# A change to a kernel

A Trainium2 kernel in raw Bass. Each change is traced through the code before it is run; then its result is given, and at the end why.

## The inputs

From the reference program:

~~~python
D_MODEL = 1024
BATCH = 1
SEQ = 512
DEPTH = 2
CTX_LEN = 256
GRID_W = 64
HA = 8
DH_A = 64
DV_A = 2 * DH_A
D_A = HA * DV_A
ROPE_BASE = 10000.0
Q_BLOCK = 128
F_GROUPS = 4
F_GROUP_W = 128
D_F = F_GROUPS * F_GROUP_W
HC = 8
HS_C = 64
D_C = HC * HS_C
LORA_W = 64
LORA_A = 64
LORA_G = 128
D_CS = 2 * D_C + 2 * LORA_W + 2 * LORA_A
D_CO = D_C + LORA_G
N_BRANCH = 3
D_FF = 2816
CONV_W = 3
LN_EPS = 1e-5
GN_EPS = HS_C * 1e-5
HEAD_NORM_EPS = 1e-5
IN_GROUPS = (('q', HA * 2 * DH_A), ('k', HA * 2 * DH_A), ('v', D_A), ('f', D_F),
             ('cs', D_CS), ('co', D_CO), ('gate', N_BRANCH * D_MODEL))
D_IN = 2 * HA * 2 * DH_A + D_A + D_F + D_CS + D_CO + N_BRANCH * D_MODEL
kernel_name = 'hybrid_diffattn_fnet_rwkv7_prefix_block'
_drawn_inputs = setup_inputs
def setup_inputs(seed: int = 0) -> dict:
    key = jax.random.key(seed)
    ks = iter(jax.random.split(key, 40))
    f32 = jnp.float32
    L, D = DEPTH, D_MODEL
    beta = (8.0 * DEPTH) ** -0.25
    def nrm(shape, scale):
        return scale * jax.random.normal(next(ks), shape, f32)
    def unif(shape, lo, hi):
        return jax.random.uniform(next(ks), shape, f32, lo, hi)
    return {
        'x': nrm((BATCH, SEQ, D), 1.0),
        'c': nrm((BATCH, D), 1.0),
        'ctx': nrm((BATCH, CTX_LEN, D), 1.0),
        'c_ctx': nrm((D,), 1.0),
        'ada_w': nrm((L, D, 6 * D), 0.5 * D ** -0.5),
        'ada_b': nrm((L, 6 * D), 0.01),
        'w_in': nrm((L, D, D_IN), D ** -0.5),
        'lam_qk': nrm((L, 4, DH_A), 0.1),
        'subln_g': 1.0 + nrm((L, DV_A), 0.02),
        'tshift_mu': unif((L, 2, D_CS + D_CO), 0.0, 0.5),
        'rw_w0': unif((L, 2, D_C), -5.0, 0.0),
        'rw_w2': nrm((L, 2, LORA_W, D_C), 0.5 * LORA_W ** -0.5),
        'rw_a0': nrm((L, 2, D_C), 0.5),
        'rw_a2': nrm((L, 2, LORA_A, D_C), 0.5 * LORA_A ** -0.5),
        'rw_g2': nrm((L, LORA_G, D_C), LORA_G ** -0.5),
        'rw_kk': 1.0 + nrm((L, D_C), 0.1),
        'rw_ka': 1.0 + nrm((L, D_C), 0.1),
        'rw_rk': nrm((L, HC, HS_C), 0.1),
        'rw_lnw': 1.0 + nrm((L, D_C), 0.02),
        'rw_lnb': nrm((L, D_C), 0.02),
        'w_pa': nrm((L, D_A, D), D_A ** -0.5),
        'w_pf': nrm((L, D_F, D), D_F ** -0.5),
        'w_pc': nrm((L, D_C, D), D_C ** -0.5),
        'w_o': nrm((L, D, D), beta * D ** -0.5),
        'ln1_g': 1.0 + nrm((L, D), 0.02),
        'ln1_b': nrm((L, D), 0.02),
        'ffn_up': nrm((L, D, 2 * D_FF), D ** -0.5),
        'ffn_conv': nrm((L, CONV_W, D_FF), CONV_W ** -0.5),
        'ffn_conv_b': nrm((L, D_FF), 0.02),
        'ffn_down': nrm((L, D_FF, D), beta * D_FF ** -0.5),
        'ln2_g': 1.0 + nrm((L, D), 0.02),
        'ln2_b': nrm((L, D), 0.02),
    }
def setup_inputs(seed=0):
    import zlib
    import numpy as np
    out = dict(_drawn_inputs(seed))
    spreads = {}
    factors = {'ctx': 3.386,
     'ada_b': 8.0,
     'lam_qk': 8.0,
     'subln_g': 43.045,
     'rw_w2': 8.0,
     'rw_a0': 6.398,
     'rw_a2': 7.756,
     'rw_kk': 8.0,
     'rw_ka': 6.442,
     'rw_rk': 3.454,
     'rw_lnw': 64.0,
     'rw_lnb': 52.939,
     'ffn_conv_b': 21.412}
    for name, (base, spread) in spreads.items():
        noise = np.random.default_rng([zlib.crc32(name.encode()), seed]).standard_normal(out[name].shape)
        drawn = base * np.exp(spread * noise) if base else spread * noise
        out[name] = __import__('jax').numpy.asarray(drawn.astype(out[name].dtype))
    for name, factor in factors.items():
        out[name] = (out[name] * factor).astype(out[name].dtype)
    return out
~~~

## The kernel

This version passes the check below. Parts that the changes do not touch are left out, as marked.

~~~python
import math
from contextlib import ExitStack, contextmanager
import numpy as np
import concourse.bass as bass
from concourse import mybir
F32 = mybir.dt.float32
I32 = mybir.dt.int32
F32R = mybir.dt.float32r
ALU = mybir.AluOpType
ACT = mybir.ActivationFunctionType
AX = mybir.AxisListType
P = 128
D_MODEL, SEQ, CTX_LEN, DEPTH, GRID_W = 1024, 512, 256, 2, 64
TOK = SEQ + CTX_LEN
# ... lines 15 to 22 left out
CTILES = D_C // P
# ... lines 24 to 35 left out
C = 64
GCOL = CTILES * P
# ... lines 38 to 43 left out
LEVELS = (1, 2, 4, 8, 16, 32)
(M_ID, M_LO, M_UP, M_LOI, M_UPI, M_LO1, M_UP1) = range(7)
def tables():
# ... lines 47 to 58 left out
    lv = [low(b) for b in LEVELS[1:]] + [low(b).T for b in LEVELS[1:]]
# ... lines 60 to 76 left out
        both = np.stack([np.cos(at) * s, -np.sin(at) * s])
# ... lines 78 to 82 left out
    def sem(name):
        if name not in sems:
            sems[name] = nc.alloc_semaphore(nc.get_next_instruction_name() + "_" + name)
        return sems[name]
# ... lines 87 to 91 left out
def bc(ap, n, axis=1):
    v = ap.unsqueeze(axis)
    shape = list(v.shape)
    shape[axis] = n
    return v.to_broadcast(shape)
def program(nc, A, out):
    with ExitStack() as top:
        def sb(scope, name, shape, dt=F32):
            return scope.enter_context(nc.sbuf_tensor(nc.get_next_instruction_name() + "_" + name, shape, dt))
        ps = top.enter_context(nc.psum_tensor("ps", [P, 4096], F32))
        bank = lambda b, n=512, o=0: ps[:, b * 512 + o:b * 512 + o + n]
# ... lines 103 to 151 left out
        def ada_add(dve, sem, u, l, m, b):
# ... lines 153 to 156 left out
            dve.tensor_tensor(o, i, bc(bias, 2, 3), ALU.add).then_inc(sem("ada_add"), 1)
# ... lines 158 to 161 left out
        with ExitStack() as sc, stage(nc) as (block, sem):
            rows = [sb(sc, f"rows{i}", [P, P]) for i in range(2 * DEPTH)]
# ... lines 164 to 206 left out
            def _(pe):
                pe.wait_ge(sem("rows_in"), 16 * len(row_src))
                pe.wait_ge(sem("const_in"), 48)
                for i, src in enumerate(rows):
                    n = (PA, PB)[i % 2]["end"]
                    pe.transpose(bank(i, n), src[0:n, :], ident[0:n, 0:n]).then_inc(sem("columns"), 1)
# ... lines 213 to 220 left out
            def _(dve):
# ... lines 222 to 226 left out
                for i in range(2 * DEPTH):
                    dst, n = (pa, pb)[i % 2][i // 2], (PA, PB)[i % 2]["end"]
                    dve.wait_ge(sem("columns"), i + 1)
                    dve.tensor_copy(dst[:, :], bank(i, n)).then_inc(sem("dve"), 1)
# ... lines 231 to 255 left out
        def split_hi(act, sem, rings, n, kt=KT):
# ... lines 257 to 260 left out
            act.activation(rings[1][:, n % n_split, 0:kt, :], rings[0][:, n % n_raw, 0:kt, :], ACT.Copy).then_inc(sem("w_hi"), 1)
        def split_lo(eng, sem, rings, n, kt=KT):
# ... lines 263 to 343 left out
        def rwkv_inputs(l, h, rings, last):
# ... lines 345 to 349 left out
            with ExitStack() as s2, stage(nc) as (block, sem):
# ... lines 351 to 355 left out
                lo = sb(s2, "lora_out", [P, 2, 2, TOK])
# ... lines 357 to 364 left out
                side = ps[:, 2048:2048 + TOK]
# ... lines 366 to 374 left out
                def _(sp):
# ... lines 376 to 381 left out
                    def store_lora(m):
                        sp.wait_ge(sem("lora"), 2 * m + 2)
                        sp.dma_start(sg_d[:, m // 4, :, m % 4, :], lo[:, m % 2, :, :]).then_inc(sem(f"lo_out{m % 2}"), 16)
# ... lines 385 to 425 left out
                def _(pe):
                    def beside(p):
# ... lines 428 to 486 left out
                def _(act):
                    def beside(p):
# ... lines 489 to 498 left out
                        if SUMS.get(p) == CTILES - 1:
                            act.wait_ge(sem("kk_ss"), 1)
                            act.activation(inv[:, :], side[0:HC, :], ACT.Sqrt).then_inc(sem("norm"), 1)
# ... lines 502 to 530 left out
                def _(dve):
                    def normed(t):
                        dve.wait_ge(sem("spread"), t + 1)
                        dve.scalar_tensor_tensor(kk[:, t, :], kf[:, t, :], col("kk", t), side, ALU.mult, ALU.mult).then_inc(sem("kk_done"), 1)
# ... lines 535 to 563 left out
        def rwkv_scan(l, s2, h, rings, o_w, last):
            G = [P, GCOL]
            two = lambda name: [sb(s2, f"{name}{d}", G) for d in range(2)]
            masks = sb(s2, "masks", [P, 7, C])
            lvm = sb(s2, "lvmasks", [P, 10, C], I32)
            reset = sb(s2, "reset", [P, GCOL])
# ... lines 570 to 573 left out
            Kttm, NAT, T, TT, Y, MT = ([spare[:, (2 * i + d) * GCOL:(2 * i + d + 1) * GCOL] for d in range(2)] for i in range(6))
            MV, U, W2s = Y, T, NAT
            sg, Lr, EN, a, Bh, Bp = (two(n) for n in ("sg", "Lr", "EN", "a", "Bh", "Bp"))
# ... lines 577 to 582 left out
            kd, Kt, rk = kI, kkI, a
            raw = lambda s: rings[0][:, (s + o_w) % 3]
            hi, lo = (lambda s, i=i: rings[i][:, (s + o_w) % 2] for i in (1, 2))
# ... lines 586 to 601 left out
            pieces = [(s, w) for s, (_, _, widths) in enumerate(slots) for w in widths]
            ends = [sum(p <= s for p, _ in pieces) for s in range(len(slots))]
            parts = []
            for i, (s, w) in enumerate(pieces):
                parts += [(i, s, w, range(0, 4)), (i, s, w, range(4, 8))] if w == BOTH[0] else [(i, s, w, range(8))]
            points = ["prod0", "turn0", "prod1", "turn1"] + [f"{k}{n}" for n in range(5) for k in ("Y", "off", "offT")]
            points += ["W1", "W2", "U0", "S0", "U1", "S1", "end"]
            wanted = ["prod0", "prod1", "W1", "W2", "U0", "S0", "U1", "S1"] + [f"Y{n}" for n in range(5)] + [f"offT{n}" for n in range(5)]
# ... lines 610 to 612 left out
            span, first = {("first", 0): (0, n_first)}, n_first
            for g in range(N_G):
                for p in points:
                    n = wanted[:share[g]].count(p)
                    span[p, g] = (first, first + n)
                    first += n
            assert first == len(parts)
            slot_group = [min(g for g in range(N_G) if span["end", g][1] >= [n for n, q in enumerate(parts) if q[1] == s][-1] + 1)
                          for s in range(len(slots))]
            turned = [s for s, (j, _, _) in enumerate(slots) if J_Q <= j < N_PROJ]
            paired = lambda w: w.rearrange("p k (c a w r) -> p (k c) w a r", c=2, a=2, w=2)
# ... lines 624 to 629 stand in the diff
            side = lambda ap, n_lv, odd: ap.rearrange("p (n w b) -> p n w b", w=2, b=LEVELS[n_lv + 1])[:, :, odd, :]
            state_of = lambda g, q: S[(2 * g + q) % 3]
            with stage(nc) as (block, sem):
                @block.sync
                def _(sp):
                    def load(s):
                        c = slots[s][1]
                        if s >= 5:
                            sp.wait_ge(sem("w_lo"), s - 4)
                        sp.dma_start(raw(s), w_src[:, :, c:c + P]).then_inc(sem(f"w_in{s % 3}"), 16)
                    def inputs(g):
                        for d in range(2):
                            r = slice(at[g][d], at[g][d] + P)
# ... lines 643 to 667 left out
                    sp.dma_start(lvm[:, :, :], A["lvmasks"]).then_inc(sem("const"), 16)
                    inputs(0)
                    sp.dma_start(rope[:, :, :], A["rope"]).then_inc(sem("rope"), 16)
                    def put_rotated(s):
                        sp.wait_ge(sem("rot"), turned.index(s) + 1)
                        sp.dma_start(rot_d[slots[s][0] - J_Q], rs[turned.index(s) % 2][:, :]).then_inc(sem("rot_out"), 16)
                    g_now, n_in = 0, 0
                    for s, (j, _, widths) in enumerate(slots):
# ... lines 676 to 702 left out
                def _(pool):
                    def split(s):
                        pool.wait_ge(sem("w_hi"), s - 1)
                        if s in turned:
                            for v in range(2):
                                m = pool.tensor_tensor(halves(lo(s))[:, :, v], paired(raw(s))[:, :, v],
                                                       halves(hi(s))[:, :, v].bitcast(F32), ALU.subtract)
                            m.then_inc(sem("w_lo"), 1)
                        else:
                            pool.tensor_tensor(lo(s), raw(s), hi(s).bitcast(F32), ALU.subtract).then_inc(sem("w_lo"), 1)
                    def rotate(s):
                        n = turned.index(s)
# ... lines 715 to 731 left out
                def _(pe):
                    def fill(point, g):
                        for i, s, (c0, n_c), ks in parts[span[point, g][0]:span[point, g][1]]:
                            if ks[0] == 0:
                                if s >= 2:
                                    pe.wait_ge(sem("w_lo"), s - 1)
                                if i >= 2:
                                    pe.wait_ge(sem("result"), i - 1)
                                    if pieces[i - 2][0] in turned:
                                        pe.wait_ge(sem("shifted"), turned.index(pieces[i - 2][0]) + 1)
                            whi, wlo = hi(s), lo(s)
                            for k in ks:
                                for v, (w, hv) in enumerate(((whi, h[0]), (whi, h[1]), (wlo, h[0]))):
                                    m = pe.matmul(bank(6 + i % 2, n_c), w[:, k, :], hv[:, k, c0:c0 + n_c],
# ... lines 746 to 748 left out
                    fill("first", 0)
                    for g in range(N_G):
                        want_y, R = want[g], rI[g % 2]
                        for d in range(2):
                            pe.wait_ge(sem("fm"), before(n_fm, g, d) + n_fm[g])
                            if d:
                                pe.wait_ge(sem("tm"), 8 * g + 4)
                            elif g:
                                pe.wait_ge(sem("S"), 2 * g)
# ... lines 758 to 773 stand in the diff
                            if d:
                                pe.wait_ge(sem("prod"), before(n_pr, g, d))
                            if want_y:
                                product(4, 0, EN[d], R[d])
                            product(4, 256, Bh[d], Kt[d])
                            fill(f"prod{d}", g)
                            pe.wait_ge(sem(f"v{d}"), 16 * (g + 1))
                            pe.wait_ge(sem("prod"), before(n_pr, g, d) + n_pr[g])
                            for b, src in ((0, Kt[d]), (1, Bp[d]), (2, Lr[d]), (3, vI[d])):
                                for t in range(CTILES):
                                    m = pe.transpose(bank(b, P, t * P), src[:, t * P:(t + 1) * P], ident[:, :])
                                m.then_inc(sem("tmm"), 1)
                            fill(f"turn{d}", g)
                        def diag(b, stat, mov, name):
                            for hh, t in HT:
                                for i in range(2):
                                    c0 = hc(hh, t)
# ... lines 791 to 831 stand in the diff
                            for hh, t in HT:
                                for i in range(2):
                                    m = pe.matmul(ps[rows(i), d * 512 + hc(hh, t):d * 512 + hc(hh, t) + C],
                                                  MT[d][rows(i), hc(hh, t):hc(hh, t) + C],
                                                  Vtm[d][rows(i), tc(t, hh):tc(t, hh) + C], start=True, stop=True)
                            m.then_inc(sem("MVmm"), 1)
                        for d in range(2):
                            pe.wait_ge(sem(f"T{d}"), 6 * g + 6)
                        for d in range(2):
                            if d:
                                pe.wait_ge(sem("W1"), 2 * g + d)
                            for t in range(CTILES):
                                for i in range(2):
                                    for hh in range(2):
                                        m = pe.matmul(ps[rows(hh), (2 + i) * 512 + t * C:(2 + i) * 512 + (t + 1) * C],
                                                      Kttm[d][rows(i), tc(t, hh):tc(t, hh) + C],
                                                      TT[d][rows(i), hc(hh, t):hc(hh, t) + C], start=True, stop=True)
# ... lines 849 to 851 left out
                        for d in range(2):
                            pe.wait_ge(sem("MV"), 2 * g + d + 1)
                            diag(4 + d, TT[d], MV[d], "W2mm")
                        fill("W2", g)
                        for q in range(2):
# ... lines 857 to 862 left out
                            pe.wait_ge(sem("S"), 2 * g + q) if g or q else None
                            for t in range(CTILES):
                                for d in range(2):
                                    i = chunk_of(d, q)
                                    for hh in range(2):
                                        m = pe.matmul(ps[rows(i), hh * 512 + t * C:hh * 512 + (t + 1) * C],
                                                      W1T[d][rows(hh), tc(t, i):tc(t, i) + C],
                                                      S_q[rows(hh), (d * CTILES + t) * C:(d * CTILES + t + 1) * C], start=True, stop=True)
                            m.then_inc(sem("Umm"), 1)
                            state = lambda d, hh, t: ps[rows(hh), (2 + d) * 512 + t * C:(2 + d) * 512 + (t + 1) * C]
                            for t in range(CTILES):
                                for d in range(2):
                                    i = chunk_of(d, q)
                                    for hh in range(2):
                                        pe.matmul(state(d, hh, t), Ktm[d][rows(i), tc(t, hh):tc(t, hh) + C],
                                                  Vtm[d][rows(i), tc(t, hh):tc(t, hh) + C], start=t == 0, stop=False,
# ... lines 879 to 881 left out
                            for t in range(CTILES):
                                for d in range(2):
                                    i = chunk_of(d, q)
                                    for hh in range(2):
                                        m = pe.matmul(state(d, hh, t), Btm[d][rows(i), tc(t, hh):tc(t, hh) + C],
                                                      U[q][rows(i), hc(hh, t):hc(hh, t) + C], start=False, stop=True,
# ... lines 888 to 891 left out
                        if want_y:
                            for d in range(2):
                                for t in range(CTILES):
                                    for i in range(2):
                                        q = chunk_of(d, i)
                                        for hh in range(2):
                                            m = pe.matmul(ps[rows(hh), (4 + d) * 512 + tc(t, i):(4 + d) * 512 + tc(t, i) + C],
                                                          state_of(g, q)[rows(hh), (d * CTILES + t) * C:(d * CTILES + t + 1) * C],
# ... lines 900 to 902 left out
                            for d in range(2):
                                if d:
                                    pe.wait_ge(sem("S"), 2 * g + 2)
                                out = lambda i, hh, t: ps[rows(hh), (2 * d + i) * 512 + t * C:(2 * d + i) * 512 + (t + 1) * C]
                                for t in range(CTILES):
                                    for i in range(2):
                                        for hh in range(2):
                                            c0 = hc(hh, t)
                                            pe.matmul(out(i, hh, t), Vtm[d][rows(i), tc(t, hh):tc(t, hh) + C], QK[d][rows(i), c0:c0 + C],
                                                      start=t == 0, stop=False, skip_group_check=True)
                                for t in range(CTILES):
                                    for i in range(2):
                                        q = chunk_of(d, i)
                                        for hh in range(2):
                                            c0 = hc(hh, t)
                                            m = pe.matmul(out(i, hh, t), U[q][rows(i), c0:c0 + C], QB[d][rows(i), c0:c0 + C],
# ... lines 919 to 924 left out
                def _(act):
                    def copy_pieces(g, *points):
                        for p in points:
                            for i, s, (c0, n_c), ks in parts[span[p, g][0]:span[p, g][1]]:
                                if ks[-1] == KT - 1:
                                    if s >= 2:
                                        act.wait_ge(sem(f"stored{s % 2}"), 16 * (s // 2))
                                    if s - 2 in turned:
                                        act.wait_ge(sem("rot"), turned.index(s - 2) + 1)
                                    act.wait_ge(sem("piece"), i + 1)
                                    act.activation(res[:, s % 2, c0:c0 + n_c], bank(6 + i % 2, n_c), ACT.Copy,
                                                   scale=DH_A ** -0.5 if J_Q <= slots[s][0] < J_K else 1.0).then_inc(sem("result"), 1)
                                    if s in turned and c0 == 0:
                                        n = turned.index(s)
                                        if n >= 2:
                                            act.wait_ge(sem("rot_out"), 16 * (n - 1))
                                        for b in range(4):
                                            m = act.activation(rs[n % 2][32 * b:32 * b + 32, :], ps[32 * (b ^ 1):32 * (b ^ 1) + 32, (6 + i % 2) * 512:(7 + i % 2) * 512],
                                                               ACT.Copy, scale=DH_A ** -0.5 if slots[s][0] < J_K else 1.0)
                                        m.then_inc(sem("shifted"), 1)
                                    if i + 1 == ends[s] and s + 2 < len(slots):
# ... lines 946 to 948 left out
                                        if s + 2 in turned:
                                            for v in range(2):
                                                m = act.activation(halves(w_out)[:, :, v], paired(w_in)[:, :, v], ACT.Copy)
                                        else:
                                            m = act.activation(w_out, w_in, ACT.Copy)
# ... lines 954 to 970 left out
                    copy_pieces(0, "first")
                    for g in range(N_G):
                        for d in range(2):
                            for n_tm, (b, dst) in enumerate(((0, Kttm), (1, Btm), (2, Ktm), (3, Vtm))):
                                act.wait_ge(sem("tmm"), 8 * g + 4 * d + n_tm + 1)
                                act.activation(dst[d][:, :], bank(b), ACT.Copy).then_inc(sem("tm"), 1)
                            copy_pieces(g, f"prod{d}", f"turn{d}")
                        for n_lv in range(5):
                            for d in range(2):
# ... lines 980 to 986 stand in the diff
                        for d in range(2):
                            act.wait_ge(sem("MVmm"), 2 * g + d + 1)
                            act.activation(MV[d][:, :], bank(d), ACT.Copy).then_inc(sem("MV"), 1)
                        copy_pieces(g, "W1")
                        for d in range(2):
                            act.wait_ge(sem("W2mm"), 2 * g + d + 1)
                            for q in range(2):
                                r = rows(chunk_of(d, q))
                                act.activation(W2s[q][r, :], ps[r, (4 + d) * 512:(5 + d) * 512], ACT.Copy).then_inc(sem("W2"), 1)
# ... lines 996 to 998 left out
                        if want[g]:
                            for d in range(2):
# ... lines 1001 to 1003 left out
                                act.activation(yo[d][:, :], bank(4 + d), ACT.Copy).then_inc(sem("YR"), 1)
                        copy_pieces(g, "S1", "end")
                @block.vector
                def _(dve):
                    def sums(g, d):
                        n = 2 * g + d
                        rev = slice(None, None, -1) if d else slice(None)
# ... lines 1011 to 1023 left out
                        dve.scalar_tensor_tensor(g3(Bp[d][:, :]), g3(a[d][:, :]), -1.0, bc(pa[l][:, PA["ka"]:PA["ka"] + 4], P, 2),
# ... lines 1025 to 1030 left out
                    def scaled(g, d):
# ... lines 1032 to 1034 left out
                        dve.tensor_tensor(Kt[d][:, :], kkI[d][:, :], Lx[:, :], ALU.mult).then_inc(sem("fm"), 1)
                        dve.wait_ge(sem("exp"), 4 * n + 2)
                        dve.tensor_tensor(Bh[d][:, :], a[d][:, :], EN[d][:, :], ALU.mult).then_inc(sem("fm"), 1)
# ... lines 1038 to 1049 left out
                    dve.memset(reset[:, :], 1.0).then_inc(sem("one"), 1)
                    dve.wait_ge(sem("one"), 1)
                    dve.memset(g8(reset[:, :])[:, :, 0:1], 0.0).then_inc(sem("one"), 1)
                    dve.wait_ge(sem("one"), 2)
# ... lines 1054 to 1057 left out
                    for g in range(N_G):
                        want_y = want[g]
                        for d in range(2):
                            pv = lambda b, o: ps[:, b * 512:(b + 2) * 512].rearrange("p (h c) -> p h c", h=2)[:, :, o:o + 256]\
# ... lines 1062 to 1068 left out
                            dve.tensor_tensor(o4(NAT[d][:, :]), pv(0, 0), mk(strict), ALU.mult).then_inc(sem("prod"), 1)
                            dve.tensor_tensor(o4(T[d][:, :]), pv(0, 256), mk(lo1), ALU.mult).then_inc(sem("prod"), 1)
                            dve.wait_ge(sem("pmm"), n_p + (4 if want_y else 3))
                            dve.tensor_tensor(o4(MT[d][:, :]), pv(2, 0), mk(strict), ALU.mult).then_inc(sem("prod"), 1)
                            if want_y:
                                dve.tensor_tensor(o4(QB[d][:, :]), pv(2, 256), mk(incl), ALU.mult).then_inc(sem("prod"), 1)
                                dve.wait_ge(sem("pmm"), n_p + n_pr[g])
                                dve.tensor_tensor(o4(QK[d][:, :]), pv(4, 0), mk(incl), ALU.mult).then_inc(sem("prod"), 1)
                            dve.wait_ge(sem("pmm"), n_p + n_pr[g])
                            dve.tensor_tensor(o4(TT[d][:, :]), pv(4, 256), mk(up1), ALU.mult).then_inc(sem("prod"), 1)
                            m8 = lambda m: masks[:, m, :].unsqueeze(1).to_broadcast([P, 8, C])
                            dve.wait_ge(sem("prod"), n_p + n_pr[g])
                            dve.tensor_tensor(g8(T[d][:, :]), g8(T[d][:, :]), m8(M_ID), ALU.add)
                            dve.tensor_tensor(g8(TT[d][:, :]), g8(TT[d][:, :]), m8(M_ID), ALU.add).then_inc(sem(f"T{d}"), 1)
                        for n_lv in range(5):
                            for d in range(2):
                                lo, up = (n_lv, 5 + n_lv) if d == 0 else (5 + n_lv, n_lv)
                                b = LEVELS[n_lv + 1]
                                s8 = lambda ap, odd: ap.rearrange("p (g n w b) -> p g n w b", g=8, w=2, b=b)[:, :, :, odd, :]
# ... lines 1088 to 1096 stand in the diff
                                elif n_lv == 3:
                                    scaled(g + 1, 0)
                                elif n_lv == 4:
                                    sums(g + 1, 1)
                        for d in range(2):
                            dve.wait_ge(sem("W1mm"), 2 * g + d + 1)
                            dve.tensor_copy(W1T[d][:, :].rearrange("p (t i c) -> p i t c", t=CTILES, i=2),
                                            ps[:, 1024:2048].rearrange("p (i c) -> p i c", i=2)[:, :, 0:256]
                                            .rearrange("p i (t c) -> p i t c", t=CTILES)).then_inc(sem("W1"), 1)
                        half = lambda b: ps[:, b * 512:(b + 2) * 512].rearrange("p (b c) -> p b c", b=2)[:, :, 0:256]
                        for q in range(2):
                            S_q, S_n = state_of(g, q), state_of(g, q + 1)
                            if q:
                                dve.wait_ge(sem("S"), 2 * g + q)
# ... lines 1111 to 1115 left out
                                    dve.wait_ge(sem("S"), 2 * g)
                            if g and want[g - 1]:
                                dve.wait_ge(sem("YRmm"), y_before(g))
                            dve.tensor_tensor(S_n[:, :].rearrange("p (g v) -> p g v", v=C),
                                              S_q[:, :].rearrange("p (g v) -> p g v", v=C),
                                              bc(PC[:, g % 2, q].rearrange("p d t -> p (d t)"), C, 2), ALU.mult).then_inc(sem("SP"), 1)
# ... lines 1122 to 1129 left out
                            dve.tensor_tensor(s_n, s_n, half(2), ALU.add).then_inc(sem("S"), 1)
# ... lines 1131 to 1138 left out
        def attention(l, oq, sm, ss, rings, last):
# ... lines 1140 to 1144 left out
            score = lambda n, c, w, o=0: ps[:, ((2 * n + c) % 3) * 1024 + o:((2 * n + c) % 3) * 1024 + o + w]
            aT_ps = lambda a, b: ps[:, 3072 + a:3072 + b]
            o_ps = bank(7, P, 384)
            n_keys = lambda u: TOK if u < LT else CTX_LEN
            k_tiles = lambda u: range(NT) if u < LT else range(LT, NT)
            with ExitStack() as sc, stage(nc) as (block, sem):
# ... lines 1151 to 1246 left out
                def _(act):
                    def v_copy(j):
                        act.wait_ge(sem("v_mm"), j + 1)
                        act.activation(vt[:, j % 2, :, :].rearrange("p t d -> p (t d)"), aT_ps(0, TOK), ACT.Copy).then_inc(sem("vt"), 1)
# ... lines 1251 to 1261 left out
                    for n, (j, u) in enumerate(units):
# ... lines 1263 to 1268 left out
                        act.activation(at[:, n % 2, 0:w], aT_ps(0, w), ACT.Copy).then_inc(sem("aT"), 1)
# ... lines 1270 to 1327 left out
        def merge_pa(l, oq, sm, ss, oc, y, rings, last):
# ... lines 1329 to 1336 left out
            with ExitStack() as sc, stage(nc) as (block, sem):
# ... lines 1338 to 1394 left out
                def _(pe):
# ... lines 1396 to 1399 left out
                    def beside(p):
# ... lines 1401 to 1445 left out
                def _(act):
                    def beside(p):
# ... lines 1448 to 1458 left out
                        if p in GATE:
# ... lines 1460 to 1463 left out
                            act.activation(gs[:, t % 2, 0:n_tok], pA, ACT.Copy).then_inc(sem("gs"), 1)
# ... lines 1465 to 1467 left out
                    def split(j):
# ... lines 1469 to 1472 left out
                        act.activation(whi(j)[:, 0:kt, :], rings[0][:, j % 3, 0:kt, :], ACT.Copy).then_inc(sem("w_hi"), 1)
                    act.wait_ge(sem("h_ms"), 1)
                    act.activation(rr[:, :], rr[:, :], ACT.Sqrt).then_inc(sem("h_std"), 1)
                    for k in range(HA):
                        act.wait_ge(sem("h_T"), k + 1)
                        act.activation(pair[0][:, k, 0:n_tok], pT(k), ACT.Copy, scale=subln[l][:, :]).then_inc(sem("o_hi"), 1)
# ... lines 1479 to 1489 left out
                def _(dve):
                    def beside(p):
# ... lines 1492 to 1518 left out
                    def even(k):
                        dve.tensor_tensor(head(k), head(k), bc(rr[:, k * nq:(k + 1) * nq], P, 2), ALU.mult).then_inc(sem("h_on"), 1)
# ... lines 1521 to 1571 left out
        def close(l, oc, y, rings, last):
# ... lines 1573 to 1582 left out
            FINAL = N - KT // 2
            KEPT = F_GROUPS * n_tok // (KT * P)
# ... lines 1585 to 1587 left out
            with ExitStack() as s2, stage(nc) as (block, sem):
# ... lines 1589 to 1592 left out
                hi, lo = (lambda n, i=i: kept_pair(n)[i - 1] if FINAL <= n < FINAL + KEPT else rings[i][:, (n + KT) % 2] for i in (1, 2))
# ... lines 1594 to 1608 left out
                yp = [sb(s2, f"y_{i}", [P, KT, n_tok], F32R) for i in ("lo", "hi")][::-1]
# ... lines 1610 to 1740 left out
                def _(act):
                    def split(n):
                        act.wait_ge(sem(f"w_in{n % 3}"), 16 * (n // 3 + (n % 3 == 2)))
                        act.wait_ge(sem("w_used"), pair_free(n))
                        act.activation(hi(n)[:, 0:kt_of(n), :], raw(n)[:, 0:kt_of(n), :], ACT.Copy).then_inc(sem("w_hi"), 1)
                    for k in range(CTILES):
                        act.activation(ocp[0][:, k, :], oc[:, k, 0:n_tok], ACT.Copy).then_inc(sem("oc_hi"), 1)
                    for n in range(N):
# ... lines 1749 to 1754 left out
                        for h in range(2):
                            kind, j, _ = dft_at.get((n, h), ("", 0, 0))
                            if kind == "of":
                                act.wait_ge(sem("ofmm"), j + 1)
                                act.activation(ofp[0][:, j, :], of_ps, ACT.Copy).then_inc(sem("of_hi"), 1)
                        if KT <= n < M:
                            act.wait_ge(sem("ysum"), n + 1)
                            act.activation(yp[0][:, n - KT, :], y[:, n - KT, 0:n_tok], ACT.Copy).then_inc(sem("y_hi"), 1)
# ... lines 1763 to 1780 left out
                def _(dve):
                    def transformed(step):
                        kind, j, i = step
                        if kind == "z":
# ... lines 1785 to 1788 left out
                            dve.tensor_copy(z[:, j % 2, 2 * i:2 * i + 2, :].rearrange("p a b -> p (a b)"), bank(4 + c % 2)).then_inc(sem("z"), 1)
# ... lines 1790 to 1863 left out
        def ffn(l, h, last):
# ... lines 1865 to 1885 left out
            FINAL = N - 2 * KL
# ... lines 1887 to 1911 left out
            with ExitStack() as s2, stage(nc) as (block, sem):
# ... lines 1913 to 1928 left out
                up = A["ffn_up"][l].rearrange("(k p) n -> p k n", p=P)
# ... lines 1930 to 1940 left out
                def _(sp):
                    for g, (kind, a, i) in enumerate(slots):
                        if g - 3 in by_dve:
                            sp.wait_ge(sem("w_lo_dve"), by_dve.index(g - 3) + 1)
                        elif g >= 3:
                            sp.wait_ge(sem("w_lo"), lo_count(g - 3))
                        if kind == "up":
                            o = (D_FF, 0)[i] + a * P
                            sp.dma_start(rings[0][:, g % 3, :, :], up[:, :, o:o + P]).then_inc(sem(f"w_in{g % 3}"), 16)
# ... lines 1950 to 1965 left out
                def _(pe):
# ... lines 1967 to 2013 left out
                    for t, n in final:
                        if n == 0:
                            released(first_user[FINAL] + t)
                        for kp in range(KL):
                            g = FINAL + n * KL + kp
                            if t == 0:
                                if g in by_dve:
                                    pe.wait_ge(sem("w_lo_dve"), by_dve.index(g) + 1)
# ... lines 2022 to 2031 left out
                def _(act):
                    def split(g):
# ... lines 2034 to 2036 left out
                        act.activation(pair(g)[0], rings[0][:, g % 3, :, :], ACT.Copy).then_inc(sem("w_hi"), 1)
                    split(1)
                    for g, (kind, j, i) in enumerate(slots):
                        if g + 2 < N:
                            split(g + 2)
                        if kind == "up" and i == 0:
# ... lines 2043 to 2045 left out
                            act.activation(cv[:, j % 2, 0:n_tok], p_of(g), ACT.Copy, scale=tap(1, j)).then_inc(sem("own"), 1)
# ... lines 2047 to 2049 left out
                        elif kind == "up":
                            act.wait_ge(sem("hf"), j + 1)
                            act.activation(hp[0][:, j % CH, :], cv[:, j % 2, 0:n_tok], ACT.Copy).then_inc(sem("hf_hi"), 1)
# ... lines 2053 to 2197 left out
~~~

## The check

Each version is built for the chip and then run in the instruction-level simulator with its race detector on. The run must end, and the outputs must be finite and agree with the reference within bounds. A version can fail by a data race, a semaphore race, a deadlock, NaN or inf, wrong values, a read of memory that it has not written, or a refusal by the build. The simulator fills memory that was never written with NaN and refuses most reads of bytes that still belong to an earlier tile. The race detector takes semaphore waits and drains, with what follows from them, as order. Queue order serves between TensorE's matmuls and transposes, except in the row-tile case below; on another engine it does not order a compute instruction's write after an earlier compute instruction's read, whatever the distance. It also counts as data races, when nothing orders them, two engines on one PSUM bank and 32-partition quadrant, reads included; two matmuls from different row tiles of one tiling mode into one bank and quadrant; and two Pool instructions in which different Q7 cores both read or both write the same 16 partitions, the cores being counted from each operand's start partition. A wait on an engine's compute instruction covers its earlier compute instructions. Most reads of SBUF or PSUM bytes last written under another tensor's name are refused, padding included.

## Change 1, to the kernel above

~~~diff
--- before.py
+++ after.py
@@ -624,6 +624,9 @@
             halves = lambda w: w.rearrange("p k (c w a r) -> p (k c) w a r", c=2, a=2, w=2)
             chunk_of = lambda d, q: q if d == 0 else 1 - q
             HT = [(hh, t) for t in range(CTILES) for hh in range(2)]
+            NEAR = [(1, t) for t in range(CTILES - 2, CTILES)]
+            FAR = [(hh, t) for hh in range(2) for t in range(CTILES) if (hh, t) not in NEAR]
+            row_of = lambda hh, t, i: i if (hh, t) in NEAR else 1 - i
             hc = lambda hh, t: (hh * CTILES + t) * C
             tc = lambda t, i: t * P + i * C
             rows = lambda i: slice(64 * i, 64 * i + 64)
@@ -758,16 +761,16 @@
                                 if want[g - 1]:
                                     pe.wait_ge(sem("YR"), y_before(g))
                                     pe.wait_ge(sem("Ysum"), y_before(g))
-                            def product(b, o, stat, mov, other=0):
+                            def product(b, o, stat, mov, turned_rows=False):
                                 for t in range(CTILES):
                                     for i in range(2):
                                         for hh in range(2):
-                                            m = pe.matmul(ps[rows(i ^ other), (b + hh) * 512 + o + t * C:(b + hh) * 512 + o + (t + 1) * C],
+                                            m = pe.matmul(ps[rows(row_of(hh, t, i) if turned_rows else i), (b + hh) * 512 + o + t * C:(b + hh) * 512 + o + (t + 1) * C],
                                                           stat[rows(hh), tc(t, i):tc(t, i) + C], mov[rows(hh), tc(t, i):tc(t, i) + C],
                                                           start=True, stop=True)
                                 m.then_inc(sem("pmm"), 1)
-                            product(0, 0, Bh[d], Kt[d], 1)
-                            product(0, 256, Kt[d], Bh[d], 1)
+                            product(0, 0, Bh[d], Kt[d], True)
+                            product(0, 256, Kt[d], Bh[d], True)
                             product(2, 0, EN[d], Kt[d])
                             if want_y:
                                 product(2, 256, Bh[d], R[d])
@@ -791,41 +794,61 @@
                                     m = pe.matmul(ps[rows(i), b * 512 + c0:b * 512 + c0 + C], stat[rows(i), c0:c0 + C],
                                                   mov[rows(i), c0:c0 + C], start=True, stop=True)
                             m.then_inc(sem(name), 1)
-                        def across(d, n_lv):
-                            for hh, t in HT:
-                                for i in range(2):
-                                    c0 = hc(hh, t)
-                                    m = pe.matmul(side(ps[rows(i), (4 + d) * 512 + c0:(4 + d) * 512 + c0 + C], n_lv, d),
-                                                  NAT[d][rows(1 - i), c0:c0 + C],
-                                                  side(T[d][rows(1 - i), c0:c0 + C], n_lv, d), start=True, stop=True)
-                            m.then_inc(sem(f"Ymm{d}"), 1)
-                        def flipped(d, n_lv, hh, t, i):
+                        def across_one(d, n_lv, hh, t, i):
+                            c0, r = hc(hh, t), rows(row_of(hh, t, i))
+                            at_c = (2 + d) * 512 + NEAR.index((hh, t)) * C if (hh, t) in NEAR else (4 + d) * 512 + c0
+                            return pe.matmul(side(ps[rows(i), at_c:at_c + C], n_lv, d), NAT[d][r, c0:c0 + C],
+                                             side(T[d][r, c0:c0 + C], n_lv, d), start=True, stop=True)
+                        def off_one(d, n_lv, hh, t, i):
+                            c0 = hc(hh, t)
+                            at_c = (2 + d) * 512 + 256 + NEAR.index((hh, t)) * C if (hh, t) in NEAR else d * 512 + c0
+                            return pe.matmul(side(ps[rows(row_of(hh, t, i)), at_c:at_c + C], n_lv, d), TT[d][rows(i), c0:c0 + C],
+                                             side(Y[d][rows(i), c0:c0 + C], n_lv, d), start=True, stop=True)
+                        def flipped_one(d, n_lv, hh, t, i):
                             c0 = hc(hh, t)
                             return pe.matmul(side(ps[rows(i), (2 + d) * 512 + c0:(2 + d) * 512 + c0 + C], n_lv, 1 - d),
                                              Y[d][rows(i), c0:c0 + C], side(TT[d][rows(i), c0:c0 + C], n_lv, 1 - d), start=True, stop=True)
+                        def across(d, n_lv):
+                            beside = [(flipped_one, n_lv - 1, 1, t) for t in range(CTILES)] if n_lv else []
+                            beside += [(across_one, n_lv, hh, t) for hh, t in NEAR]
+                            for n, (hh, t) in enumerate(FAR):
+                                for i in range(2):
+                                    m = across_one(d, n_lv, hh, t, i)
+                                    if n < len(beside):
+                                        one, lv, bh, bt = beside[n]
+                                        m = one(d, lv, bh, bt, i)
+                                        if one is flipped_one:
+                                            mT = m
+                            m.then_inc(sem(f"Ymm{d}"), 1)
+                            if n_lv:
+                                mT.then_inc(sem(f"offTb{d}"), 1)
                         def both_off(d, n_lv):
-                            for hh, t in HT:
+                            beside = [(off_one, hh, t) for hh, t in NEAR] + [(flipped_one, 0, t) for t in range(CTILES)]
+                            for n, (hh, t) in enumerate(FAR):
                                 for i in range(2):
-                                    c0 = hc(hh, t)
-                                    m = pe.matmul(side(ps[rows(1 - i), d * 512 + c0:d * 512 + c0 + C], n_lv, d), TT[d][rows(i), c0:c0 + C],
-                                                  side(Y[d][rows(i), c0:c0 + C], n_lv, d), start=True, stop=True)
-                                    mT = flipped(d, n_lv, hh, t, i)
+                                    m = off_one(d, n_lv, hh, t, i)
+                                    one, bh, bt = beside[n]
+                                    mT = one(d, n_lv, bh, bt, i)
                             m.then_inc(sem(f"off{d}"), 1)
                             mT.then_inc(sem(f"offT{d}"), 1)
                         pe.wait_ge(sem("tm"), 8 * g + 8)
                         for n_lv in range(5):
                             for d in range(2):
                                 pe.wait_ge(sem(f"T{d}"), 6 * g + n_lv + 1)
+                                if n_lv >= 2:
+                                    pe.wait_ge(sem(f"TTb{d}"), 4 * g + n_lv - 1)
                                 across(d, n_lv)
                             fill(f"Y{n_lv}", g)
                             for d in range(2):
                                 pe.wait_ge(sem(f"Y{d}"), 5 * g + n_lv + 1)
+                                if n_lv:
+                                    pe.wait_ge(sem(f"TTb{d}"), 4 * g + n_lv)
                                 if n_lv < 4:
                                     both_off(d, n_lv)
                                 else:
                                     for hh, t in HT:
                                         for i in range(2):
-                                            m = flipped(d, n_lv, hh, t, i)
+                                            m = flipped_one(d, n_lv, hh, t, i)
                                     m.then_inc(sem(f"offT{d}"), 1)
                                 fill((f"off{n_lv}", f"offT{n_lv}")[d], g)
                         for d in range(2):
@@ -980,7 +1003,10 @@
                                 act.wait_ge(sem(f"Ymm{d}"), 5 * g + n_lv + 1)
                                 if n_lv:
                                     act.wait_ge(sem(f"offT{d}"), 5 * g + n_lv)
-                                act.activation(side(Y[d][:, :], n_lv, d), side(bank(4 + d), n_lv, d), ACT.Copy).then_inc(sem(f"Y{d}"), 1)
+                                    act.wait_ge(sem(f"offTb{d}"), 4 * g + n_lv)
+                                n_far = len(FAR) * C
+                                act.activation(side(Y[d][:, 0:n_far], n_lv, d), side(bank(4 + d, n_far), n_lv, d), ACT.Copy)
+                                act.activation(side(Y[d][:, n_far:GCOL], n_lv, d), side(bank(2 + d, GCOL - n_far), n_lv, d), ACT.Copy).then_inc(sem(f"Y{d}"), 1)
                             copy_pieces(g, f"Y{n_lv}", f"off{n_lv}", f"offT{n_lv}")
                             if n_lv == 2 and g + 1 < N_G:
                                 decays(g + 1, 0)
@@ -1088,9 +1114,21 @@
                                 lm = lambda m, odd: bc(side(lvm[:, m, :], n_lv, odd), 8)
                                 if n_lv < 4:
                                     dve.wait_ge(sem(f"off{d}"), 4 * g + n_lv + 1)
-                                    dve.copy_predicated(s8(T[d][:, :], d), lm(lo, d), s8(bank(d), d))
+                                    dve.copy_predicated(s8(T[d][:, :], d)[:, 0:6], lm(lo, d)[:, 0:6], s8(bank(d), d)[:, 0:6])
+                                    dve.copy_predicated(s8(T[d][:, :], d)[:, 6:8], lm(lo, d)[:, 6:8], s8(bank(2 + d), d)[:, 4:6])
+                                first = slice(0, 4 if n_lv < 4 else 8)
                                 dve.wait_ge(sem(f"offT{d}"), 5 * g + n_lv + 1)
-                                dve.copy_predicated(s8(TT[d][:, :], 1 - d), lm(up, 1 - d), s8(bank(2 + d), 1 - d)).then_inc(sem(f"T{d}"), 1)
+                                dve.copy_predicated(s8(TT[d][:, :], 1 - d)[:, first], lm(up, 1 - d)[:, first],
+                                                    s8(bank(2 + d), 1 - d)[:, first]).then_inc(sem(f"T{d}"), 1)
+                            if n_lv < 4:
+                                for d in range(2):
+                                    up = 5 + n_lv if d == 0 else n_lv
+                                    b = LEVELS[n_lv + 1]
+                                    s8 = lambda ap, odd: ap.rearrange("p (g n w b) -> p g n w b", g=8, w=2, b=b)[:, :, :, odd, :]
+                                    lm = lambda m, odd: bc(side(lvm[:, m, :], n_lv, odd), 8)
+                                    dve.wait_ge(sem(f"offTb{d}"), 4 * g + n_lv + 1)
+                                    dve.copy_predicated(s8(TT[d][:, :], 1 - d)[:, 4:8], lm(up, 1 - d)[:, 4:8],
+                                                        s8(bank(2 + d), 1 - d)[:, 4:8]).then_inc(sem(f"TTb{d}"), 1)
                             if g + 1 < N_G:
                                 if n_lv == 2:
                                     sums(g + 1, 0)
~~~

### Trace

1. The diff, hunk by hunk.
- Constants: NEAR, FAR and `row_of` are added. With CTILES = 4, NEAR is (1,2),(1,3) and FAR is (0,0)..(0,3),(1,0),(1,1). `row_of` gives i for NEAR and 1-i for FAR.
- `product`: the two products into banks 0 and 1 (later NAT and T) get output rows from `row_of`.
- PE chain: `across`, `both_off` and `flipped` are rebuilt. Bank 2+d now holds three things: NEAR across at columns 0..127, NEAR off at 256..383, and flipped at 0..511. New semaphores are `offTb{d}` and the waits on `TTb{d}`.
- ACT: the Y copy is split into bank 4+d (384 columns) and bank 2+d (128 columns), with a new wait on `offTb`.
- DVE: the T update is split over bank d and bank 2+d. The TT update is split into groups 0:4 (with `T{d}`) and 4:8 (with `TTb{d}`).

2. Do the stored rows agree? NAT and T hold chunk i of a FAR block on rows 1-i and of a NEAR block on rows i. `across_one` reads both NAT and T at `rows(row_of(hh, t, i))` and writes rows(i), so Y is unflipped. `off_one` reads TT and Y at rows(i) and writes `rows(row_of(...))`, which is T's layout. T and NAT agree block by block. The mask tables' contents are left out; the passing kernel applies the same masks to flipped T and unflipped TT, and each mask is one [P, C] slab over all blocks.

3. Do row tiles share a bank and quadrant? In `product`, row tile hh goes to bank b+hh, so each bank sees one row tile. In bank 4+d, `across` writes half i from row tile 1-i only. In bank d, `both_off` writes half 1-i from row tile i only. In bank 2+d, half i is written by row tile i in NEAR across (r = i), NEAR off (out rows i) and flipped. One row tile per bank half holds within `product`, and within across, off and flipped, so neither group raises a conflict in itself.

4. Are bytes in bank 2+d overwritten too early? Level 0: across puts NEAR Y at 0..127. ACT reads it and increments `Y{d}`, which PE awaits before `both_off` writes flipped hh=0 over 0..255 and NEAR off at 256..383. DVE reads 256..383 and then 0..255, the latter incrementing `T{d}`. PE waits `T{d}` >= 6g+2 before across(d,1), which writes flipped hh=1 to 256..511 and NEAR Y to 0..127. A wait on an engine's compute instruction covers its earlier compute instructions, so both DVE reads precede it. Overwriting between levels is closed.

5. Can the waits lock up? `TTb{d}` reaches 4g+n after across(d,n) gives `offTb`. At n_lv = 1, across needs no `TTb`, and `both_off` needs 4g+1. DVE reaches that loop after `off` and `offT` of both d at level 0, which PE issued before across(·,1). At n_lv = 4, across needs 4g+3 and the final flipped needs 4g+4, which follows from the flipped hh=1 of level 3 inside across(·,4). Each group adds four `TTb` increments per d, matching 4g. No cycle appears.

6. Which matmul carries `off{d}`? In `both_off`, beside is NEAR off for n = 0,1, then flipped (0,0)..(0,3) for n = 2..5. At n = 5, i = 1, the order is `m = off_one(...)` for (1,1) and then `mT = one(...)`, flipped (0,3). `m.then_inc(sem(f"off{d}"), 1)` therefore fires with one matmul still to come: flipped (0,3), i = 1, writing rows 64..127 of bank 2+d at columns 192 and up.
DVE waits only `off{d}` >= 4g+n_lv+1. It then runs the bank d copy and next `copy_predicated(s8(T[d][:, :], d)[:, 6:8], ..., s8(bank(2 + d), d)[:, 4:6])`. The wait on `offT{d}` stands after that read. So is mT ordered before the read of bank 2+d? Nothing in these lines does it. The intervening DVE copy only consumes time. Columns differ (256..383 against 192..255), but bank and quadrants 2 and 3 are the same. The Trainium skill's PSUM page says a different address in one bank and quadrant still collides. The old code read only bank d at this point, where no later matmul of the level wrote. This is an unordered PE write and DVE read, already at g = 0, n_lv = 0, d = 0.

7. Which matmul carries `offTb{d}`? In across for n_lv >= 1, beside is flipped (1,0)..(1,3) for n = 0..3, then NEAR across for n = 4,5. The last flipped is at n = 3, i = 1, and `mT.then_inc(sem(f"offTb{d}"), 1)` sits on it. After it come four FAR across into bank 4+d and four NEAR across into bank 2+d. DVE waits `offTb{d}` and reads `s8(bank(2 + d), 1 - d)[:, 4:8]` while PE may still write columns 0..127 of that bank. This is a second PE-against-DVE conflict.

8. Does ACT stay off bank 2+d meanwhile? ACT at level n waits `Ymm{d}`, `offT{d}` and `offTb{d}`, and reads `side(bank(2 + d, GCOL - n_far), n_lv, d)`. DVE reads 256..511 of the same bank after `offTb{d}` alone and increments `TTb{d}` afterwards. ACT has no wait on `TTb`, and DVE has none on `Y{d}`. For g = 0, n = 1, d = 0, both reads are released by across(0,1) and no line orders one after the other. The PSUM page reports a ScalarE read against a VectorE read raising the collision, and the check counts reads. This is a third conflict.

9. Remaining places. ACT overwrites Y[d] at level n only after `offT` and `offTb` of the level before, so flipped's stationary operand survives. TT groups 4:8 are updated before off(n) reads them, through the `TTb` >= 4g+n wait. DVE's write of TT groups 4:8 comes after flipped hh=1 has read them, by `offTb`; off of that level also read them, but it was issued earlier on PE. Shapes: 384 and 128 columns divide by 2b up to 64, and the predicate, output and data slices are 6, 2 and 4 groups each. W1 waits `T{d}` >= 6g+6; the DVE `TTb` increments of level 3 precede that level-4 increment, so TT is whole.

10. Weighing. Values, shapes and semaphore counts hold together on a serial reading. The failure lies in PSUM bank sharing: bank 2+d is read by DVE after signals which do not cover later PE writes into it, and DVE and ACT read it without mutual order. The one in step 6 is met first, at level 0 of the first group; steps 7 and 8 follow at level 1. The orders are missing from the waits themselves, so the race detector should report a data race.

Verdict before the run: it fails with a data race (chance of passing: 4 in 100).

### Result

The version failed with a data race.

~~~text
PsumBankConflict: PSUM bank conflict (core 0): DVE READ(ps) and the earlier PE WRITE(ps) both use PSUM bank 2, partitions 64-95, and nothing orders them: the earlier instruction is PE instruction #1412 and engine DVE is only synchronized with PE instructions through #1411.
Prior Instruction I-3217 :  PE Matmult out=[dt.float32@ps_set+263362:[[4096, 64], [4, 16], [1, 2]]] in=[dt.float32@I-49_x_set+396482:[[6144, 64], [4, 16], [1, 2]], dt.float32@I-49_x_set+397504:[[6144, 64], [1, 64]]] start_tensor_calc=True stop_tensor_calc=True tile_size=(64, 64) tile_position=(64, 64)  update:S[I-3219_offT0]++1
Current Instruction I-12771 : DVE CopyPredicated out=[dt.float32@I-49_x_set+2432:[[6144, 128], [4, 32], [1, 2]]] in=[dt.int32@I-1930_lvmasks_set:[[640, 128], [0, 2], [4, 16], [1, 2]], dt.float32@ps_set+1280:[[4096, 128], [4, 32], [1, 2]]] 
~~~

## Trying a fix

Step 6: PE #1412 is flipped (0,3), i = 1, from column 194 of bank 2, carrying `offT0`; DVE I-12771 reads from column 256, synchronized only through #1411, the `off0` carrier. Steps 7 and 8 need the same cure: DVE after `Ymm{d}`, ACT after `TTb{d}`.

~~~diff
--- before.py
+++ after.py
@@ -1007,4 +1007,6 @@
                                 n_far = len(FAR) * C
                                 act.activation(side(Y[d][:, 0:n_far], n_lv, d), side(bank(4 + d, n_far), n_lv, d), ACT.Copy)
+                                if n_lv:
+                                    act.wait_ge(sem(f"TTb{d}"), 4 * g + n_lv)
                                 act.activation(side(Y[d][:, n_far:GCOL], n_lv, d), side(bank(2 + d, GCOL - n_far), n_lv, d), ACT.Copy).then_inc(sem(f"Y{d}"), 1)
                             copy_pieces(g, f"Y{n_lv}", f"off{n_lv}", f"offT{n_lv}")
@@ -1116,4 +1118,5 @@
                                     dve.wait_ge(sem(f"off{d}"), 4 * g + n_lv + 1)
                                     dve.copy_predicated(s8(T[d][:, :], d)[:, 0:6], lm(lo, d)[:, 0:6], s8(bank(d), d)[:, 0:6])
+                                    dve.wait_ge(sem(f"offT{d}"), 5 * g + n_lv + 1)
                                     dve.copy_predicated(s8(T[d][:, :], d)[:, 6:8], lm(lo, d)[:, 6:8], s8(bank(2 + d), d)[:, 4:6])
                                 first = slice(0, 4 if n_lv < 4 else 8)
@@ -1127,5 +1130,5 @@
                                     s8 = lambda ap, odd: ap.rearrange("p (g n w b) -> p g n w b", g=8, w=2, b=b)[:, :, :, odd, :]
                                     lm = lambda m, odd: bc(side(lvm[:, m, :], n_lv, odd), 8)
-                                    dve.wait_ge(sem(f"offTb{d}"), 4 * g + n_lv + 1)
+                                    dve.wait_ge(sem(f"Ymm{d}"), 5 * g + n_lv + 2)
                                     dve.copy_predicated(s8(TT[d][:, :], 1 - d)[:, 4:8], lm(up, 1 - d)[:, 4:8],
                                                         s8(bank(2 + d), 1 - d)[:, 4:8]).then_inc(sem(f"TTb{d}"), 1)
~~~

`offT{d}` sits on the last matmul of `both_off`, and `Ymm{d}` at 5g+n_lv+2 on the last of the next `across`, so both DVE reads follow every write. `TTb{d}` at 4g+n_lv puts the ACT read after the DVE read. The new waits could deadlock, but that `across` needs only older `TTb` counts, and DVE signals `TTb` before `sums` and `scaled`. The remaining risk is a hidden value or layout fault. Chance of passing: 86 in 100.

The patched version passed the check.

The pass confirms the waits together; no hunk was run alone, and the patched version was not run on a chip. It cures the fault by ordering the accesses. It gives up the late TT read running beside the NEAR matmuls, and ACT's NEAR read beside that TT read. The `offTb{d}` wait on ACT was redundant after `Ymm{d}` already in the change, since both counts come from the same `across` and `Ymm{d}` sits on its last matmul, after the one that carries `offTb{d}`. The second `offT{d}` wait on DVE below level 4 is redundant since the patch. The change's split stays.

## Why change 1 failed

The rule is in the check's text: two engines on one PSUM bank and quadrant need an order, reads included. In the passing kernel the wait on `off{d}` guarded bank d alone, and in the levels DVE read bank 2+d only after `offT{d}`.

The Trainium skill's PSUM page says that such an overlap raises an error and can return wrong data, even on different columns, so the hazard is real on a chip. Whether this pair would overlap there, behind the bank d copy, is not run.

The trace in hindsight. Step 6 decided it and holds. Steps 7 and 8 name two further conflicts, in front of which the failing run stopped. The patched version orders both pairs as well, so its pass does not show whether either would have been reported.

Step 2 leans on mask tables that are left out. The patched version keeps that row layout and its values passed, which makes the step's reading likely; the failing run itself does not settle it.

To carry over. When results move into a PSUM bank that other matmuls also fill, check that each read is ordered with every matmul into that bank and quadrant, even if the columns differ. Either the read waits on that matmul or a later one, or the matmul waits for the read, directly or through what follows from other waits and drains. Check too that readers on two engines are ordered with each other.
